# A change to a kernel

A Trainium2 kernel in raw Bass. Each change is traced through the code before it is run; then its result is given, and at the end why.

## The inputs

From the reference program:

~~~python
D_MODEL = 2048
BATCH = 1
SEQ = 256
DEPTH = 1
CHUNK = 64
M_HEADS = 4
M_QK_DIM = 128
M_V_DIM = 256
M_CONV = 4
A_HEADS = 8
A_HEAD_DIM = 128
A_PAST_CHUNKS = 8
A_MAX_REL = 128
D_FF = 5632
FFN_CONV = 3
EPS = 1e-6
NEG = -1e30
M_QK = M_HEADS * M_QK_DIM
M_V = M_HEADS * M_V_DIM
A_W = A_HEADS * A_HEAD_DIM
SPLITS = (M_QK, M_QK, M_V, M_V, M_HEADS, M_HEADS, A_W, A_W, A_W, D_MODEL, D_MODEL)
PROJ_WIDTH = sum(SPLITS)
kernel_name = "hybrid_mlstm_chunkattn_convffn"
_drawn_inputs = setup_inputs
def setup_inputs(seed: int = 0) -> dict:
    key = jax.random.key(seed)
    ks = jax.random.split(key, 24)
    f32 = jnp.float32
    def nrm(k, shape, scale):
        return jax.random.normal(k, shape, f32) * scale
    return {
        "x": nrm(ks[0], (BATCH, SEQ, D_MODEL), 1.0),
        "norm_mix": 1.0 + nrm(ks[1], (DEPTH, D_MODEL), 0.02),
        "w_in": nrm(ks[2], (DEPTH, D_MODEL, PROJ_WIDTH), D_MODEL ** -0.5),
        "conv_qk_w": nrm(ks[3], (DEPTH, M_CONV, 2 * M_QK), M_CONV ** -0.5),
        "conv_qk_b": nrm(ks[4], (DEPTH, 2 * M_QK), 0.02),
        "b_igate": nrm(ks[5], (DEPTH, M_HEADS), 0.1),
        "b_fgate": jnp.linspace(3.0, 6.0, M_HEADS, dtype=f32)[None, :] + nrm(ks[6], (DEPTH, M_HEADS), 0.1),
        "m_norm": 1.0 + nrm(ks[7], (DEPTH, M_V), 0.02),
        "rel_bias": nrm(ks[8], (DEPTH, A_HEADS, 2 * A_MAX_REL + 1), 0.5),
        "gate_bias": nrm(ks[9], (DEPTH, 2, D_MODEL), 0.02),
        "w_branch_m": nrm(ks[10], (DEPTH, M_V, D_MODEL), M_V ** -0.5),
        "w_branch_a": nrm(ks[11], (DEPTH, A_W, D_MODEL), A_W ** -0.5),
        "w_out": nrm(ks[12], (DEPTH, D_MODEL, D_MODEL), D_MODEL ** -0.5),
        "norm_ffn": 1.0 + nrm(ks[13], (DEPTH, D_MODEL), 0.02),
        "w_up": nrm(ks[14], (DEPTH, D_MODEL, 2 * D_FF), D_MODEL ** -0.5),
        "conv_ffn_w": nrm(ks[15], (DEPTH, FFN_CONV, D_FF), FFN_CONV ** -0.5),
        "conv_ffn_b": nrm(ks[16], (DEPTH, D_FF), 0.02),
        "w_down": nrm(ks[17], (DEPTH, D_FF, D_MODEL), D_FF ** -0.5),
        "norm_final": 1.0 + nrm(ks[18], (D_MODEL,), 0.02),
    }
def setup_inputs(seed=0):
    import zlib
    import numpy as np
    out = dict(_drawn_inputs(seed))
    spreads = {}
    factors = {'norm_mix': 4.713,
     'conv_qk_b': 64.0,
     'b_igate': 200.0,
     'm_norm': 22.757,
     'gate_bias': 8.0,
     'norm_ffn': 10.454,
     'conv_ffn_b': 15.061,
     'norm_final': 22.861}
    for name, (base, spread) in spreads.items():
        noise = np.random.default_rng([zlib.crc32(name.encode()), seed]).standard_normal(out[name].shape)
        drawn = base * np.exp(spread * noise) if base else spread * noise
        out[name] = __import__('jax').numpy.asarray(drawn.astype(out[name].dtype))
    for name, factor in factors.items():
        out[name] = (out[name] * factor).astype(out[name].dtype)
    return out
~~~

## The kernel

This version passes the check below. Parts that the changes do not touch are left out, as marked.

~~~python
from contextlib import ExitStack
import concourse.bass as bass
from concourse import mybir
F32 = mybir.dt.float32
F32R = mybir.dt.float32r
BF16 = mybir.dt.bfloat16
ALU = mybir.AluOpType
ACT = mybir.ActivationFunctionType
AX_X = mybir.AxisListType.X
P = 128
CHUNK = 64
EPS = 1e-6
BIG = 1e30
COLS = 256
TILE_K = 8
AHEAD = 2
HALF_K = TILE_K // 2
RAW_SLOTS = 4
HALF_SLOTS = 2 * AHEAD
WARM_UP = 26
class OwnSteps:
    def __init__(self, eng, sem):
        self.eng, self.sem, self.base, self.count = eng, sem, 0, 0
    def add(self, ins):
        ins.then_inc(self.sem, 1)
        self.count += 1
    def settle(self):
        self.eng.wait_ge(self.sem, self.base + self.count)
    def enter(self, i, per):
        self.loop_base, self.per = self.base + self.count, per
        self.base, self.count = self.loop_base + i * per, 0
    def leave(self, times):
        assert self.count == self.per, (self.count, self.per)
        self.base, self.count = self.loop_base + times * self.per, 0
def hybrid_block(nc, x, norm_mix, w_in, conv_qk_w, conv_qk_b, b_igate, b_fgate, m_norm, rel_bias, gate_bias,
                 w_branch_m, w_branch_a, w_out, norm_ffn, w_up, conv_ffn_w, conv_ffn_b, w_down, norm_final, out):
    _, S, D = x.shape
    D_FF = w_down.shape[1]
    M_H = b_igate.shape[1]
    M_V = m_norm.shape[1]
    M_QK = conv_qk_w.shape[2] // 2
    DK, DV = M_QK // M_H, M_V // M_H
    A_H = rel_bias.shape[1]
    A_W = w_branch_a.shape[1]
    DH = A_W // A_H
    REL = rel_bias.shape[2]
    A_MAX_REL = REL // 2
    TT = S // P
    KD, KV, KF = D // P, M_V // P, D_FF // P
# ... lines 50 to 58 left out
    DOWN_TILES = [TILE_K] * (KF // TILE_K) + [KF % TILE_K]
    NDT = len(DOWN_TILES)
    M_IT, A_IT, G_IT, B_IT, O_IT, U_IT, D_IT = 2, A_H // 2, 2, 4, 4, D_FF // COLS, 4
# ... lines 62 to 67 left out
    LAST_TILE, LAST_GROUP = t, g
    A_GATES = 3 * A_IT
    def place(name, i):
        t0, g0, tiles, groups = seg[name]
        return t0 + i * tiles, g0 + i * groups
    tpad = nc.dram_tensor("tpad_scratch", (A_H, 3 * P), F32, kind="Internal")
    x2_dram = nc.dram_tensor("x2_scratch", (P, KD * S), F32, kind="Internal").ap()
    with ExitStack() as ctx:
        def sb(name, shape, dt=F32):
            return ctx.enter_context(nc.sbuf_tensor(name, shape, dt))
        def sem(name):
            return ctx.enter_context(nc.semaphore(name))
        def region(kib, *sets):
            made = []
            for one in sets:
                with ExitStack() as s:
                    made += [s.enter_context(nc.sbuf_tensor(n, shape, dt)) for n, shape, dt in one]
            ctx.enter_context(nc.sbuf_tensor(f"hold_{made[0].name}", [P, kib * 256], F32))
            return made
# ... lines 87 to 116 left out
        x_rows, wif_raw, wif_parts, x_again, x_stage = (named[n] for n in ("x_rows", "wif_raw", "wif_parts", "x_again", "x_stage"))
# ... lines 118 to 132 left out
        vec = sb("vec", [P, P + 4 * KF])
        small = sb("small", [P, 32 + TT * M_H])
        ccol = small[:, 32:32 + TT * M_H]
        main = ctx.enter_context(nc.psum_tensor("main", [P, 2, 2, 512], F32))
        aux = ctx.enter_context(nc.psum_tensor("aux", [P, 4, 512], F32))
        def row_bank(f):
            return aux[:, f, :] if f < 4 else main[:, f // 2 - 2, f % 2, :]
        x_in = [sem(f"x_in{k}") for k in range(2 * TT)]
        w_loaded = [sem(f"w_loaded{k}") for k in range(RAW_SLOTS)]
        mix_in, vec_in, wif_in, rel_in, tpad_out, hankel_in = (
            sem(n) for n in ("mix_in", "vec_in", "wif_in", "rel_in", "tpad_out", "hankel_in"))
        x3_in, rows_stored = (sem(n) for n in ("x3_in", "rows_stored"))
        x_again_in = [sem(f"x_again_in{k}") for k in range(2)]
        x2_stored = [sem(f"x2_stored{k}") for k in range(2)]
        hi_ready, lo_ready, half_used, low_copied, group_summed = (
            sem(n) for n in ("hi_ready", "lo_ready", "half_used", "low_copied", "group_summed"))
        pool_const, wif_hi, wif_lo, vec_t, vec_ready, rel_pad = (
            sem(n) for n in ("pool_const", "wif_hi", "wif_lo", "vec_t", "vec_ready", "rel_pad"))
        x_sq, x_ss, x_rms, x_r, x_scaled_first, x_scaled_later, x_turned, h_hi, h_lo, wif_placed = (
            sem(n) for n in ("x_sq", "x_ss", "x_rms", "x_r", "x_scaled_first", "x_scaled_later", "x_turned", "h_hi",
                            "h_lo", "wif_placed"))
        if_done, if_low, z_ready, log_term, c_row_ready, c_turned, c_ready, bias_ready = (
            sem(n) for n in ("if_done", "if_low", "z_ready", "log_term", "c_row_ready", "c_turned", "c_ready",
                            "bias_ready"))
        first_tap, conv_done, mqk_ready, mqk_done, decay_ready, mprob_ready, mnum_done, floor_ready = (
            sem(n) for n in ("first_tap", "conv_done", "mqk_ready", "mqk_done", "decay_ready", "mprob_ready",
                            "mnum_done", "floor_ready"))
        h_ready, hsq_ready, mss_done, mrms_ready, mo_ready, hm_ready, hm_hi, hm_lo, eps_ready, inv_ready, hsq_summed = (
            sem(n) for n in ("h_ready", "hsq_ready", "mss_done", "mrms_ready", "mo_ready", "hm_ready", "hm_hi", "hm_lo",
                            "eps_ready", "inv_ready", "hsq_summed"))
        a_scored, a_max, a_exp, a_prob, a_turned, a_copied, a_out, ha_hi, ha_lo, gate_done = (
            sem(n) for n in ("a_scored", "a_max", "a_exp", "a_prob", "a_turned", "a_copied", "a_out", "ha_hi", "ha_lo",
                            "gate_done"))
        merged_ready, merged_hi, merged_lo, xs_copied, x2_sq, h2_hi, h2_lo, acc_ready, ss_done, rms_ready, r_ready = (
            sem(n) for n in ("merged_ready", "merged_hi", "merged_lo", "xs_copied", "x2_sq", "h2_hi", "h2_lo",
                            "acc_ready", "ss_done", "rms_ready", "r_ready"))
        u_scaled, u_tap, u_conv, u_act, u_silu_done, act_hi, act_lo = (
            sem(n) for n in ("u_scaled", "u_tap", "u_conv", "u_act", "u_silu_done", "act_hi", "act_lo"))
        xt_done, x2_ready = sem("xt_done"), sem("x2_ready")
        x3_ready, x3_sq, x3_final, fin_ss, fin_rms, fin_r, rows_turned, rows_a, rows_v = (
            sem(n) for n in ("x3_ready", "x3_sq", "x3_final", "fin_ss", "fin_rms", "fin_r", "rows_turned", "rows_a",
                            "rows_v"))
        act_own, dve_own, pool_own = sem("act_own"), sem("dve_own"), sem("pool_own")
        V_MIX, V_FFN, V_FIN, V_CW, V_CB, V_MN, V_GB = 0, 16, 32, 48, 80, 88, 96
        V_UW, V_UB = P, P + 3 * KF
        def vcol(c):
            return vec[:, bass.ds(c, 1)]
        def turn_bank(k):
            return (main[:, 1, k % 6, :] if k % 6 < 2 else aux[:, k % 6 - 2, :])[:, 0:S]
        block = ctx.enter_context(nc.Block())
        def tile_rows(j_in_seg, name):
            return DOWN_TILES[j_in_seg % NDT] if name == "D" else TILE_K
        @block.sync
        def _(sp):
            xr = x[0].rearrange("(t p) d -> p t d", p=P)
            sp.dma_start(vec_rows[V_MIX:V_MIX + KD, 0, :], norm_mix[0].rearrange("(r p) -> r p", p=P)).then_inc(mix_in, 16)
            for k in range(2 * TT):
                tt, half = k % 2, slice(k // 2 * (D // 2), (k // 2 + 1) * (D // 2))
                sp.dma_start(x_rows[:, tt, half], xr[:, tt, half]).then_inc(x_in[k], 16)
            def load(n, j, w, k0, kn, col):
                if not (isinstance(n, int) and n < RAW_SLOTS):
                    sp.wait_ge(lo_ready, 2 * (n - RAW_SLOTS + 1))
                src = w[0, k0 * P:(k0 + kn) * P, bass.ds(col, COLS)].rearrange("(k p) c -> p k c", p=P)
                sp.dma_start(raw[:, j % RAW_SLOTS, 0:kn, :], src).then_inc(w_loaded[j % RAW_SLOTS], 16)
            def load_group(n, j, w, col, count=2):
                for k in range(count):
                    load(n + k, j + k, w, k * TILE_K, TILE_K, col)
            def load_vectors():
                for r0, ap in ((V_FFN, norm_ffn[0].rearrange("(r p) -> r p", p=P)),
                               (V_FIN, norm_final.rearrange("(r p) -> r p", p=P)),
                               (V_CW, conv_qk_w[0].rearrange("k (r p) -> (k r) p", p=P)),
                               (V_CB, conv_qk_b[0].rearrange("(r p) -> r p", p=P)), (V_MN, m_norm[0].rearrange("(r p) -> r p", p=P)),
                               (V_GB, gate_bias[0].rearrange("k (r p) -> (k r) p", p=P))):
                    sp.dma_start(vec_rows[r0:r0 + ap.shape[0], 0, :], ap).then_inc(vec_in, 16)
                cw = conv_ffn_w[0].rearrange("k (r p) -> (k r) p", p=P)
                sp.dma_start(vec_rows[0:2 * KF, 1, :], cw[0:2 * KF, :]).then_inc(vec_in, 16)
                sp.dma_start(vec_rows[0:KF, 2, :], cw[2 * KF:3 * KF, :]).then_inc(vec_in, 16)
                sp.dma_start(vec_rows[KF:2 * KF, 2, :], conv_ffn_b[0].rearrange("(r p) -> r p", p=P)).then_inc(vec_in, 16)
# ... lines 211 to 247 left out
            for f in range(8):
                tt, q = f % 2, f // 2
                sp.wait_ge(rows_a if f % 2 == 0 else rows_v, f // 2 + 1)
                sp.dma_start(outr[:, tt, q * 512:(q + 1) * 512], rows_out[:, tt, q * 512:(q + 1) * 512]).then_inc(rows_stored, 16)
            sp.wait_ge(rows_stored, 8 * 16)
        @block.gpsimd
        def _(pool):
# ... lines 255 to 257 left out
            nc.gpsimd.affine_select(out=ident[:], in_=ident[:], compare_op=ALU.not_equal, fill=1.0, base=0,
                                    pattern=[[-1, P]], channel_multiplier=1).then_inc(pool_const, 1)
            own.add(nc.gpsimd.memset(wif_raw[:], 0.0))
            own.settle()
            wi = w_in[0].rearrange("(k p) c -> p k c", p=P)
            with nc.allow_non_contiguous_dma(reason="four columns of each gate"):
                pool.dma_start(wif_raw[:, :, 0:2 * M_H], wi[:, :, offset["mi"]:offset["mi"] + 2 * M_H]).then_inc(wif_in, 16)
                pool.dma_start(if_bias[0:M_H, 0:1], b_igate.rearrange("a h -> h a")).then_inc(wif_in, 16)
                pool.dma_start(if_bias[32:32 + M_H, 0:1], b_fgate.rearrange("a h -> h a")).then_inc(wif_in, 16)
            pool.dma_start(rel_rows[:, 0:REL], rel_bias[0]).then_inc(rel_in, 16)
            for buf, value in ((future, 0.0), (ident_half, 0.0), (pick, 0.0), (ones, 1.0)):
                own.add(nc.gpsimd.memset(buf[:], value))
            own.settle()
            nc.gpsimd.affine_select(out=future[:], in_=future[:], compare_op=ALU.is_ge, fill=BIG, base=0,
                                    pattern=[[1, P]], channel_multiplier=-1).then_inc(pool_const, 1)
            nc.gpsimd.affine_select(out=ident_half[:], in_=ident_half[:], compare_op=ALU.not_equal, fill=1.0, base=0,
                                    pattern=[[-1, P]], channel_multiplier=1).then_inc(pool_const, 1)
            nc.gpsimd.affine_select(out=pick[:], in_=pick[:], compare_op=ALU.not_equal, fill=1.0, base=0,
                                    pattern=[[-1, M_H], [0, P]], channel_multiplier=1).then_inc(pool_const, 1)
            pool.wait_ge(x_r, 1)
            for q in range(1, 4):
                for tt in range(TT):
                    piece = x_rows[:, tt, q * (D // 4):(q + 1) * (D // 4)]
                    nc.gpsimd.tensor_scalar(piece, piece, small[:, 4 + tt:5 + tt], None, ALU.mult).then_inc(x_scaled_later, 1)
            pool.wait_ge(wif_in, 3 * 16)
            nc.gpsimd.tensor_copy(wif_raw[:, :, 32:32 + M_H], wif_raw[:, :, M_H:2 * M_H]).then_inc(wif_placed, 1)
            pool.wait_ge(rel_pad, 1)
            pool.dma_start(tpad.ap(), rel_rows[:]).then_inc(tpad_out, 16)
            pool.wait_ge(tpad_out, 16)
            pool.wait_ge(x_turned, KD)
            pool.wait_ge(wif_lo, 1)
            for b in range(2):
                src = bass.AP(tensor=tpad, offset=1 + P * b, ap=[[1, P], [3 * P, A_H], [1, P]])
                pool.dma_start(hankel[:, :, b, :], src).then_inc(hankel_in, 16)
            pool.wait_ge(hankel_in, 32)
            for part, b in ((0, 0), (1, 1), (2, 0)):
                own.add(nc.gpsimd.tensor_copy(bias_qk[:, :, part * P:(part + 1) * P], hankel[:, :, b, ::-1]))
            own.settle()
            for part in (0, 2):
                nc.gpsimd.memset(bias_qk[0:CHUNK, :, part * P + CHUNK:(part + 1) * P], -BIG).then_inc(bias_ready, 1)
            for i in range(M_IT):
                for h in range(2):
                    pool.wait_ge(hsq_ready, 2 * i + h + 1)
                    nc.gpsimd.tensor_tensor(hsq[:, h, 0], hsq[:, h, 0], hsq[:, h, 1], ALU.add).then_inc(hsq_summed, 1)
                for h in range(2):
                    pool.wait_ge(inv_ready, i + 1)
                    own.add(nc.gpsimd.tensor_tensor(hval[:, h], hval[:, h], inv[:, h:h + 1, :].to_broadcast([P, 2, S]), ALU.mult))
                    own.settle()
                    pool.wait_ge(mo_ready, 2 * i + h + 1)
                    nc.gpsimd.tensor_tensor(hm_values[:, 4 * i + 2 * h:4 * i + 2 * h + 2, 0:S], hval[:, h],
                                            mo_sum[:, h], ALU.mult).then_inc(hm_ready, 1)
            for half in range(2):
                pool.wait_ge(merged_ready, (half + 1) * B_IT)
                for tt in range(TT):
                    pool.dma_start(x_again[:, half * B_IT:(half + 1) * B_IT, tt, :],
                                   x[0, tt * P:(tt + 1) * P, half * (D // 2):(half + 1) * (D // 2)].rearrange(
                                       "p (m c) -> p m c", c=COLS)).then_inc(x_again_in[half], 16)
            with pool.Fori(0, O_IT) as i:
                for c in range(2):
                    pool.wait_ge(x2_ready, 2 * i + c + 1)
                    pool.dma_start(x2_dram[:, bass.ds((2 * i + c) * 2 * S, 2 * S)],
                                   sums[:, c].rearrange("p a s -> p (a s)")).then_inc(x2_stored[c], 16)
            for c in range(2):
                pool.wait_ge(x2_stored[c], O_IT * 16)
            pool.wait_ge(half_used, 2 * seg["D"][0])
            pool.dma_start(x3[:].rearrange("p k s -> p (k s)"), x2_dram).then_inc(x3_in, 16)
        @block.scalar
        def _(act):
            own = OwnSteps(act, act_own)
            A = nc.scalar.activation
            def ahead(name, i, j):
                t0, _, tiles, _ = seg[name]
                slot, kh = (j + AHEAD) % RAW_SLOTS, tile_rows(j + AHEAD, name) // 2
                act.wait_ge(w_loaded[slot], 16 * ((t0 + j + AHEAD) // RAW_SLOTS + 1) + i * (16 * tiles // RAW_SLOTS))
                for f in range(2):
                    act.wait_ge(half_used, 2 * (t0 + j) + f + 1 + i * (2 * tiles))
                    A(parts[:, (2 * j + f) % HALF_SLOTS, 0:kh, 0, :], raw[:, slot, f * kh:(f + 1) * kh, :],
                      ACT.Copy).then_inc(hi_ready, 1)
            def copy_low(name, i, c, last_j, scale=1.0):
                t0, g0, tiles, groups = seg[name]
                act.wait_ge(half_used, 2 * (t0 + last_j + 1) + i * (2 * tiles))
                A(lows[:, c % 2], main[:, c % 2, :, S:2 * S], ACT.Copy, scale=scale).then_inc(low_copied, 1)
            def summed(name, i, c):
                _, g0, _, groups = seg[name]
                act.wait_ge(group_summed, g0 + c + 1 + i * groups)
            act.wait_ge(eps_ready, 1)
            own.add(A(small[:, 30:31], small[:, 31:32], ACT.Sqrt))
            for k in range(2 * TT):
                tt, half = k % 2, slice(k // 2 * (D // 2), (k // 2 + 1) * (D // 2))
                act.wait_ge(x_in[k], 16)
                if k >= 2:
                    act.wait_ge(x_sq, k - 1)
                A(junk[:, tt * (D // 2):(tt + 1) * (D // 2)], x_rows[:, tt, half], ACT.Square,
                  accum_out=small[:, k:k + 1]).then_inc(x_sq, 1)
            act.wait_ge(x_ss, 1)
            A(small[:, 6:8], small[:, 4:6], ACT.Sqrt, bias=small[:, 31:32], scale=1.0 / D).then_inc(x_rms, 1)
            act.wait_ge(vec_t, 1)
            A(vec[:, V_MIX:V_MIX + KD], aux[:, 3, 0:KD], ACT.Copy).then_inc(vec_ready, 1)
            act.wait_ge(vec_ready, 1)
            for q in range(4):
                for k in range(4 * q, 4 * q + 4):
                    act.wait_ge(x_turned, k + 1)
                    A(h_parts[:, k, 0:S], turn_bank(k), ACT.Copy, scale=vcol(V_MIX + k)).then_inc(h_hi, 1)
                j, f = q // 2, q % 2
                if f == 0:
                    act.wait_ge(w_loaded[j], 16)
                A(parts[:, q, :, 0, :], raw[:, j, f * HALF_K:(f + 1) * HALF_K], ACT.Copy).then_inc(hi_ready, 1)
            act.wait_ge(wif_placed, 1)
            A(wif_parts[:, :, 0, :], wif_raw[:], ACT.Copy).then_inc(wif_hi, 1)
            def gates_low():
                act.wait_ge(if_done, 1)
                own.add(A(if_low_sb[:, 0, :], aux[0:64, 0, S:2 * S], ACT.Copy))
                A(if_low_sb[:, 1, :], aux[64:128, 0, 0:S], ACT.Copy).then_inc(if_low, 1)
            def gates_log():
                act.wait_ge(z_ready, 1)
                own.add(A(abs_row[:], z_row[:], ACT.Abs))
                own.settle()
                own.add(A(log_row[:], abs_row[:], ACT.Exp, scale=-1.0))
                own.settle()
                A(log_row[:], log_row[:], ACT.Ln, bias=1.0).then_inc(log_term, 1)
            def turn_c():
                act.wait_ge(c_turned, 1)
                A(ccol, aux[:, 1, 0:TT * M_H], ACT.Copy).then_inc(c_ready, 1)
            for i in range(M_IT):
                def first_taps(which):
                    summed("M", i, which)
                    for c in range(2):
                        ch = M_H * which + 2 * i + c
                        A(conv_out[:, c, :], conv_in[:, c, 4:4 + S], ACT.Identity, scale=vcol(V_CW + 3 * 8 + ch),
                          bias=vcol(V_CB + ch)).then_inc(first_tap, 1)
                def conv_silu(which):
                    act.wait_ge(conv_done, 2 * i + which + 1)
                    A((mq, mk)[which][:], conv_out[:], ACT.Silu).then_inc(mqk_ready, 1)
                def decays():
                    for h in range(2):
                        act.wait_ge(mqk_done, 2 * i + h + 1)
                        hd = 2 * i + h
                        own.add(A(decay[:, h, 0:S], aux[:, 2 + h, 0:S], ACT.Exp, bias=ccol[:, hd:hd + 1], scale=-1.0))
                        A(decay[:, h, S:S + P], aux[:, 2 + h, S:S + P], ACT.Exp, bias=ccol[:, M_H + hd:M_H + hd + 1],
                          scale=-1.0).then_inc(decay_ready, 1)
                ahead("M", i, 0)
                ahead("M", i, 1)
                copy_low("M", i, 0, 1)
                if i == 0:
                    act.wait_ge(vec_t, 2)
                    A(vec[:, KD:P + 4 * KF], aux[:, 3, KD:P + 4 * KF], ACT.Copy).then_inc(vec_ready, 1)
                    act.wait_ge(vec_ready, 2)
                first_taps(0)
# ... lines 406 to 426 left out
                for h in range(2):
                    act.wait_ge(mnum_done, 2 * i + h + 1)
                    if i:
                        act.wait_ge(hm_ready, M_H // 2)
                    A(inv[:, h, :], aux[:, 2 + h, S:2 * S], ACT.Exp, scale=-1.0).then_inc(floor_ready, 1)
                for h in range(2):
                    act.wait_ge(h_ready, 2 * i + h + 1)
# ... lines 434 to 440 left out
                A(inv[:], aux[:, 2, :].rearrange("p (h s) -> p h s", h=2), ACT.Sqrt, bias=small[:, 31:32],
                  scale=1.0 / DV).then_inc(mrms_ready, 1)
                ahead("M", i, 11)
                copy_low("M", i, 5, 11)
                summed("M", i, 5)
                A(mo_sum[:, 1], mo_sum[:, 1], ACT.Sigmoid).then_inc(mo_ready, 1)
            def gate(name, i, c, index):
                summed(name, i, c)
                for k in range(2):
                    A(gates[:, bass.ds(2 * index + k, 1), :], sums[:, 0, k:k + 1, :], ACT.Sigmoid,
                      bias=vcol(2 * index + k + V_GB)).then_inc(gate_done, 1)
            with act.Fori(0, A_IT) as i:
# ... lines 453 to 457 left out
                for h in range(2):
                    act.wait_ge(a_max, 2 * i + h + 1)
                    A(scores[:, h, 0:P], scores[:, h, 0:P], ACT.Exp, bias=small[:, 8 + 2 * h:9 + 2 * h],
                      accum_out=small[:, 12 + 2 * h:13 + 2 * h]).then_inc(a_exp, 1)
                    A(scores[:, h, P:3 * P], scores[:, h, P:3 * P], ACT.Exp, bias=small[:, 9 + 2 * h:10 + 2 * h],
                      accum_out=small[:, 13 + 2 * h:14 + 2 * h]).then_inc(a_exp, 1)
                ahead("A", i, 7)
                copy_low("A", i, 3, 7)
# ... lines 466 to 468 left out
                for h in range(2):
                    act.wait_ge(a_turned, 2 * i + h + 1)
                    A(probs_t[:, h], aux[:, 2 + h, 0:3 * P], ACT.Copy).then_inc(a_copied, 1)
                ahead("A", i, 9)
                copy_low("A", i, 4, 9)
                gate("A", i, 4, 3 * i + 1)
                ahead("A", i, 10)
                act.wait_ge(a_out, i + 1)
                A(ha_parts[:, bass.ds(2 * i, 2), 0:S], aux[:, 0, :].rearrange("p (h s) -> p h s", h=2), ACT.Copy).then_inc(ha_hi, 1)
                ahead("A", i, 11)
                copy_low("A", i, 5, 11)
                gate("A", i, 5, 3 * i + 2)
            with act.Fori(0, G_IT) as i:
                for c in range(2):
                    ahead("G", i, 2 * c)
                    for k in range(2):
                        both, values = (buf[:, bass.ds(4 * i + 2 * c + k, 1), :] for buf in (hm_parts, hm_values))
                        A(both[:, :, S:2 * S], values[:, :, 0:S], ACT.Copy,
                          scale=vcol(4 * i + 2 * c + k + V_MN)).then_inc(hm_hi, 1)
                    ahead("G", i, 2 * c + 1)
                    copy_low("G", i, c, 2 * c + 1)
                    gate("G", i, c, 2 * i + c + A_GATES)
            act.wait_ge(ha_lo, A_IT)
            with act.Fori(0, B_IT) as i:
                for c in range(2):
# ... lines 494 to 497 left out
                    act.wait_ge(merged_ready, 2 * i + c + 1)
                    A(merged_parts[:, bass.ds(4 * i + 2 * c, 2), 0:S], sums[:, 0], ACT.Copy).then_inc(merged_hi, 1)
            act.wait_ge(x_again_in[0], TT * 16)
            with act.Fori(0, O_IT) as i:
                for c in range(2):
                    A(x_stage[:].rearrange("p t (o c) -> p o t c", o=1), x_again[:, bass.ds(2 * i + c, 1), :, :], ACT.Copy).then_inc(xs_copied, 1)
                    ahead("O", i, 2 * c)
                    ahead("O", i, 2 * c + 1)
                    copy_low("O", i, c, 2 * c + 1)
                    act.wait_ge(x2_ready, 2 * i + c + 1)
                    for k in range(2):
                        A(h_parts[:, bass.ds(4 * i + 2 * c + k, 1), 0:S], sums[:, c, k:k + 1, :], ACT.Copy,
                          scale=vcol(4 * i + 2 * c + k + V_FFN)).then_inc(h2_hi, 1)
                    A(squares[:], sums[:, c], ACT.Square).then_inc(x2_sq, 1)
                act.wait_ge(x_again_in[1], TT * 16)
            def up(i, first):
                ahead("U", i, 0)
                ahead("U", i, 1)
                if first:
                    act.wait_ge(ss_done, 1)
                    A(r_bc[:], aux[:, 0, 0:S], ACT.Sqrt, bias=small[:, 31:32], scale=1.0 / D).then_inc(rms_ready, 1)
                copy_low("U", i, 0, 1)
                for k in range(2):
# ... lines 521 to 528 left out
                act.wait_ge(u_act, i + 1)
                A(act_parts[:, bass.ds(2 * i, 2), 0:S], sums[:, 1], ACT.Copy).then_inc(act_hi, 1)
            up(0, True)
            with act.Fori(1, U_IT) as i:
                up(i, False)
            def down(i, last):
                for c in range(2):
                    for k in range(NDT):
                        j = NDT * c + k
                        if not (last and j >= 2 * NDT - AHEAD):
                            ahead("D", i, j)
                    copy_low("D", i, c, NDT * (c + 1) - 1)
                    act.wait_ge(x3_ready, 2 * i + c + 1)
                    A(squares[:], x3[:, bass.ds(4 * i + 2 * c, 2), :], ACT.Square).then_inc(x3_sq, 1)
# ... lines 543 to 545 left out
            act.wait_ge(fin_ss, 1)
            A(small[:, 2:4], row_bank(7)[:, 0:TT], ACT.Sqrt, bias=small[:, 31:32], scale=1.0 / D).then_inc(fin_rms, 1)
            act.wait_ge(fin_r, 1)
            for f in range(0, 8, 2):
                tt, q = f % 2, f // 2
                act.wait_ge(rows_turned, f + 1)
                A(rows_out[:, tt, q * 512:(q + 1) * 512], row_bank(f), ACT.Copy, scale=small[:, 4 + tt:5 + tt]).then_inc(rows_a, 1)
        @block.vector
        def _(dve):
            own = OwnSteps(dve, dve_own)
            V = nc.vector
            def ahead(name, i, j):
                t0, _, tiles, _ = seg[name]
                slot, kh = (j + AHEAD) % RAW_SLOTS, tile_rows(j + AHEAD, name) // 2
                for f in range(2):
                    dve.wait_ge(hi_ready, 2 * (t0 + j + AHEAD) + f + 1 + i * (2 * tiles))
                    place = parts[:, (2 * j + f) % HALF_SLOTS, 0:kh]
                    V.tensor_tensor(place[:, :, 1, :], raw[:, slot, f * kh:(f + 1) * kh, :],
                                    place[:, :, 0, :].bitcast(F32), ALU.subtract).then_inc(lo_ready, 1)
            def add_group(name, i, c, dst, scale=1.0):
                _, g0, _, groups = seg[name]
                dve.wait_ge(low_copied, g0 + c + 1 + i * groups)
                V.scalar_tensor_tensor(dst, main[:, c % 2, :, 0:S], scale, lows[:, c % 2], ALU.mult, ALU.add).then_inc(group_summed, 1)
            def summed(name, i, c):
                _, g0, _, groups = seg[name]
                dve.wait_ge(group_summed, g0 + c + 1 + i * groups)
            V.memset(small[:, 31:32], EPS).then_inc(eps_ready, 1)
            own.add(V.memset(acc[:], 0.0))
            own.add(V.memset(conv_in[:, :, 0:4], 0.0))
            dve.wait_ge(x_sq, 2 * TT)
            V.tensor_tensor(small[:, 4:6], small[:, 0:2], small[:, 2:4], ALU.add).then_inc(x_ss, 1)
            dve.wait_ge(x_rms, 1)
            V.reciprocal(small[:, 4:6], small[:, 6:8]).then_inc(x_r, 1)
            dve.wait_ge(x_r, 1)
            for tt in range(TT):
                piece = x_rows[:, tt, 0:D // 4]
                V.tensor_scalar(piece, piece, small[:, 4 + tt:5 + tt], None, ALU.mult).then_inc(x_scaled_first, 1)
            for q in range(4):
                for k in range(4 * q, 4 * q + 4):
                    dve.wait_ge(h_hi, k + 1)
                    V.scalar_tensor_tensor(h_parts[:, k, S:2 * S], turn_bank(k), vcol(V_MIX + k),
                                           h_parts[:, k, 0:S].bitcast(F32), ALU.mult, ALU.subtract).then_inc(h_lo, 1)
                dve.wait_ge(hi_ready, q + 1)
                V.tensor_tensor(parts[:, q, :, 1, :], raw[:, q // 2, (q % 2) * HALF_K:(q % 2 + 1) * HALF_K],
                                parts[:, q, :, 0, :].bitcast(F32), ALU.subtract).then_inc(lo_ready, 1)
            dve.wait_ge(wif_hi, 1)
            V.tensor_tensor(wif_parts[:, :, 1, :], wif_raw[:], wif_parts[:, :, 0, :].bitcast(F32), ALU.subtract).then_inc(wif_lo, 1)
            dve.wait_ge(rel_in, 16)
            V.tensor_copy(rel_rows[:, REL:3 * P],
                          rel_rows[:, REL - 1:REL].to_broadcast([A_H, 3 * P - REL])).then_inc(rel_pad, 1)
            def gate_rows():
                dve.wait_ge(if_low, 1)
                own.add(V.tensor_tensor(if_sum[:], aux[0:64, 0, 0:S], if_low_sb[:, 0, :], ALU.add))
                own.settle()
                own.add(V.tensor_tensor(if_sum[:], if_sum[:], if_low_sb[:, 1, :], ALU.add))
                own.settle()
                own.add(V.tensor_scalar(li_row[:], if_sum[0:M_H, :], if_bias[0:M_H, 0:1], None, ALU.add))
                V.tensor_scalar(z_row[:], if_sum[32:32 + M_H, :], if_bias[32:32 + M_H, 0:1], None, ALU.add).then_inc(z_ready, 1)
            def running_rows():
                dve.wait_ge(log_term, 1)
                own.add(V.scalar_tensor_tensor(z_row[:], z_row[:], 0.0, log_row[:], ALU.min, ALU.subtract))
                own.settle()
                dve.wait_ge(pool_const, 4)
                own.add(V.tensor_tensor_scan(abs_row[:], ones[0:M_H, :], z_row[:], 0.0, ALU.mult, ALU.add))
                own.settle()
                V.tensor_tensor(li_row[:], li_row[:], abs_row[:], ALU.subtract).then_inc(c_row_ready, 1)
                dve.wait_ge(c_row_ready, 1)
                own.add(V.tensor_tensor_scan(g_row[:], li_row[:], li_row[:], -3e38, ALU.max, ALU.max))
                own.settle()
                V.tensor_tensor(m_row[:], abs_row[:], g_row[:], ALU.add).then_inc(c_row_ready, 1)
            for i in range(M_IT):
# ... lines 617 to 643 left out
                for h in range(2):
                    dve.wait_ge(decay_ready, 2 * i + h + 1)
                    V.scalar_tensor_tensor(mprobs[:, h], aux[:, h, 0:3 * P], DK ** -0.5, decay[:, h], ALU.mult,
                                           ALU.mult).then_inc(mprob_ready, 1)
                ahead("M", i, 7)
                add_group("M", i, 3, mv[:, :, DV:2 * DV])
                ahead("M", i, 8)
                for h in range(2):
# ... lines 652 to 660 left out
                    V.tensor_tensor(hval[:, h], aux[:, h, :].rearrange("p (v s) -> p v s", v=2),
                                    inv[:, h:h + 1, :].to_broadcast([P, 2, S]), ALU.mult).then_inc(h_ready, 1)
                ahead("M", i, 9)
                if i:
# ... lines 665 to 671 left out
            with dve.Fori(0, A_IT) as i:
# ... lines 673 to 679 left out
                for h in range(2):
# ... lines 681 to 687 left out
                    V.tensor_scalar(small[:, 8 + 2 * h:10 + 2 * h], small[:, 16 + 2 * h:18 + 2 * h], -1.0, None,
                                    ALU.mult).then_inc(a_max, 1)
                for h in range(2):
                    dve.wait_ge(a_exp, 4 * i + 2 * h + 2)
# ... lines 692 to 694 left out
                    V.tensor_scalar(scores[:, h, P:3 * P], scores[:, h, P:3 * P], small[:, 21 + 2 * h:22 + 2 * h], None,
                                    ALU.mult).then_inc(a_prob, 1)
                for c in range(2):
                    ahead("A", i, 7 + 2 * c)
# ... lines 699 to 707 left out
            with dve.Fori(0, G_IT) as i:
                for c in range(2):
                    ahead("G", i, 2 * c)
                    for k in range(2):
                        dve.wait_ge(hm_hi, 4 * i + 2 * c + k + 1)
                        both, values = (buf[:, bass.ds(4 * i + 2 * c + k, 1), :] for buf in (hm_parts, hm_values))
                        V.scalar_tensor_tensor(both[:, :, 0:S], values[:, :, 0:S], vcol(4 * i + 2 * c + k + V_MN),
                                               both[:, :, S:2 * S].bitcast(F32), ALU.mult, ALU.subtract).then_inc(hm_lo, 1)
                    ahead("G", i, 2 * c + 1)
                    add_group("G", i, c, sums[:, 0])
            dve.wait_ge(gate_done, 2 * KD)
            with dve.Fori(0, B_IT) as i:
                own.enter(i, 4)
# ... lines 721 to 733 left out
            with dve.Fori(0, O_IT) as i:
                for c in range(2):
# ... lines 736 to 743 left out
                    for k in range(2):
                        dve.wait_ge(h2_hi, 4 * i + 2 * c + k + 1)
                        dst = h_parts[:, bass.ds(4 * i + 2 * c + k, 1), :]
                        V.scalar_tensor_tensor(dst[:, :, S:2 * S], sums[:, c, k:k + 1, :], vcol(4 * i + 2 * c + k + V_FFN),
                                               dst[:, :, 0:S].bitcast(F32), ALU.mult, ALU.subtract).then_inc(h2_lo, 1)
                    dve.wait_ge(x2_sq, 2 * i + c + 1)
                    V.tensor_tensor(acc[:], acc[:], squares[:], ALU.add).then_inc(acc_ready, 1)
# ... lines 751 to 756 left out
            def up(i, first):
# ... lines 758 to 765 left out
                summed("U", i, 0)
                V.tensor_tensor(u_conv_in[:, :, 2:2 + S], sums[:, 0], r_two, ALU.mult).then_inc(u_scaled, 1)
                for c in range(2):
                    dve.wait_ge(u_tap, 2 * i + c + 1)
# ... lines 770 to 772 left out
                for c in range(2):
                    V.scalar_tensor_tensor(u_conv_out[:, c, :], u_conv_in[:, c, 0:S], vcol(2 * i + c + V_UW),
                                           u_conv_out[:, c, :], ALU.mult, ALU.add).then_inc(u_conv, 1)
                ahead("U", i, 2)
                dve.wait_ge(u_conv, 2 * i + 2)
# ... lines 778 to 782 left out
                dve.wait_ge(u_silu_done, i + 1)
                V.tensor_tensor(sums[:, 1], sums[:, 1], u_silu[:], ALU.mult).then_inc(u_act, 1)
                dve.wait_ge(act_hi, i + 1)
                dst = act_parts[:, bass.ds(2 * i, 2), :]
# ... lines 787 to 793 left out
            def down(i, last):
                for c in range(2):
# ... lines 796 to 808 left out
                    for k in range(2):
                        one = x3[:, bass.ds(4 * i + 2 * c + k, 1), :]
                        V.tensor_scalar(one, one, vcol(4 * i + 2 * c + k + V_FIN), None, ALU.mult).then_inc(x3_final, 1)
            with dve.Fori(0, D_IT - 1) as i:
                own.enter(i, 2)
# ... lines 814 to 816 left out
            dve.wait_ge(fin_rms, 1)
            V.reciprocal(small[:, 4:6], small[:, 2:4]).then_inc(fin_r, 1)
            dve.wait_ge(fin_r, 1)
            for f in range(1, 8, 2):
                tt, q = f % 2, f // 2
                dve.wait_ge(rows_turned, f + 1)
                V.tensor_scalar(rows_out[:, tt, q * 512:(q + 1) * 512], row_bank(f), small[:, 4 + tt:5 + tt], None,
                                ALU.mult).then_inc(rows_v, 1)
        @block.tensor
        def _(pe):
            mm = nc.tensor.matmul
            def multiply(name, i, j, moving, k0, first, last, rows_so_far=None, high=0):
                t0, g0, tiles, groups = seg[name]
                hi = slice(high, high + S)
                kh, c = tile_rows(j, name) // 2, group_of(name, j)
                for f in range(2):
                    pe.wait_ge(lo_ready, 2 * (t0 + j) + f + 1 + i * (2 * tiles))
                    if rows_so_far:
                        rows_so_far(k0 + (f + 1) * kh)
                    if f == 0 and first and not (isinstance(i, int) and g0 + c - 1 + i * groups <= 0):
                        pe.wait_ge(group_summed, g0 + c - 1 + i * groups)
                    for k in range(kh):
                        for b in range(2):
                            w = parts[:, (2 * j + f) % HALF_SLOTS, k, :, b * P:(b + 1) * P]
                            start, stop = first and f == 0 and k == 0, last and f == 1 and k == kh - 1
                            bank, move = main[:, c % 2, b, :], moving[:, k0 + f * kh + k, :]
                            if stop:
                                mm(bank[:, hi], w[:, 1, :], move[:, hi], start=False, stop=False)
                                ins = mm(bank, w[:, 0, :], move, start=start, stop=True)
                            else:
                                mm(bank, w[:, 0, :], move, start=start, stop=False)
                                ins = mm(bank[:, hi], w[:, 1, :], move[:, hi], start=False, stop=False)
                    ins.then_inc(half_used, 1)
            def multiply_rows(name, i, j, k0, first, last):
                t0, g0, tiles, groups = seg[name]
                c = group_of(name, j)
                for f in range(2):
# ... lines 854 to 856 left out
                    for k in range(HALF_K):
                        kk = k0 + f * HALF_K + k
                        for b in range(TT):
# ... lines 860 to 865 left out
                            else:
                                mm(bank, hi, w, start=first and f == 0 and k == 0, stop=False)
                                ins = mm(bank[:, 0:COLS], lo, w[:, 0:COLS], start=False, stop=False)
                    ins.then_inc(half_used, 1)
            def group_of(name, j):
                return j // NDT if name == "D" else j if name == "B" else j // 2
            def project(name, i, c, moving=None):
                for k in range(2):
                    if moving is None:
                        multiply_rows(name, i, 2 * c + k, k * TILE_K, k == 0, k == 1)
                    else:
                        multiply(name, i, 2 * c + k, moving, k * TILE_K, k == 0, k == 1)
            pe.wait_ge(pool_const, 1)
            for _ in range(WARM_UP):
                mm(aux[:, 2, 0:P], ident[:], ident[:], start=True, stop=True)
            pe.wait_ge(mix_in, 16)
            nc.tensor.transpose(aux[:, 3, 0:KD], vec_rows[V_MIX:V_MIX + KD, 0, :], ident[0:KD, 0:KD]).then_inc(vec_t, 1)
            def turn(ks):
                for k in ks:
                    if k == 5:
                        pe.wait_ge(vec_ready, 1)
                    if k >= 6:
                        pe.wait_ge(h_lo, k - 5)
                    if k % 4 == 0 and k:
                        pe.wait_ge(x_scaled_later, k // 4 * TT)
                    for tt in range(TT):
                        ins = nc.tensor.transpose(turn_bank(k)[:, tt * P:(tt + 1) * P], x_rows[:, tt, k * P:(k + 1) * P], ident[:])
                    ins.then_inc(x_turned, 1)
            pe.wait_ge(x_scaled_first, TT)
            turn(range(0, 8))
            for i in range(M_IT):
                if i == 0:
                    def follow(ready):
                        if ready > HALF_K:
                            turn(range(ready, min(ready + HALF_K, KD)) if ready >= 2 * HALF_K else range(0))
                        pe.wait_ge(h_lo, ready)
                    multiply("M", 0, 0, h_parts, 0, True, False, follow)
                    multiply("M", 0, 1, h_parts, TILE_K, False, True, follow)
                    pe.wait_ge(vec_in, 9 * 16)
                    nc.tensor.transpose(aux[:, 3, 0:P], vec_rows[:, 0, :], ident[:])
                    nc.tensor.transpose(aux[:, 3, P:P + 2 * KF], vec_rows[0:2 * KF, 1, :], ident[0:2 * KF, 0:2 * KF])
                    nc.tensor.transpose(aux[:, 3, P + 2 * KF:P + 4 * KF], vec_rows[0:2 * KF, 2, :],
                                        ident[0:2 * KF, 0:2 * KF]).then_inc(vec_t, 1)
                    pe.wait_ge(wif_lo, 1)
                    for k in range(KD):
                        ins = mm(aux[:, 0, :], wif_parts[:, k].rearrange("p a c -> p (a c)"), h_parts[:, k, :],
                                 start=k == 0, stop=k == KD - 1)
                    ins.then_inc(if_done, 1)
                else:
                    project("M", i, 0, h_parts)
                project("M", i, 1, h_parts)
                project("M", i, 2)
                multiply_rows("M", i, 6, 0, True, False)
# ... lines 919 to 993 left out
            with pe.Fori(0, O_IT) as i:
                for c in range(2):
# ... lines 996 to 1006 left out
                    ins.then_inc(xt_done, 1)
            pe.wait_ge(h2_lo, KD // 2)
            multiply("U", 0, 0, h_parts, 0, True, False)
            pe.wait_ge(h2_lo, KD)
            multiply("U", 0, 1, h_parts, TILE_K, False, True)
            pe.wait_ge(acc_ready, 2 * O_IT)
# ... lines 1013 to 1025 left out
            def turn_rows(f):
                tt, q = f % 2, f // 2
                for c in range(4):
                    ins = nc.tensor.transpose(row_bank(f)[:, c * P:(c + 1) * P], x3[:, 4 * q + c, tt * P:(tt + 1) * P], ident[:])
                ins.then_inc(rows_turned, 1)
            pe.wait_ge(x3_final, KD - 2)
            for f in range(6):
                turn_rows(f)
# ... lines 1034 to 1037 left out
            ins.then_inc(fin_ss, 1)
            pe.wait_ge(x3_final, KD)
            turn_rows(6)
            pe.wait_ge(fin_rms, 1)
            turn_rows(7)
_INS = ["x", "norm_mix", "w_in", "conv_qk_w", "conv_qk_b", "b_igate", "b_fgate", "m_norm", "rel_bias", "gate_bias",
        "w_branch_m", "w_branch_a", "w_out", "norm_ffn", "w_up", "conv_ffn_w", "conv_ffn_b", "w_down", "norm_final"]
def kernel(**inputs):
# ... lines 1046 to 1051 left out
    for name in _INS:
        a = _np.ascontiguousarray(inputs[name])
        arrays[f"in_{name}_dram"] = a
        args.append(nc.dram_tensor(f"in_{name}_dram", a.shape, _mybir.dt.from_np(a.dtype), kind="ExternalInput").ap())
    shape = arrays["in_x_dram"].shape
    args.append(nc.dram_tensor("out_0_dram", shape, _mybir.dt.float32, kind="ExternalOutput").ap())
# ... lines 1058 to 1061 left out
~~~

## The check

Each version is built for the chip and then run in the instruction-level simulator with its race detector on. The run must end, and the outputs must be finite and agree with the reference within bounds. A version can fail by a data race, a semaphore race, a deadlock, NaN or inf, wrong values, a read of memory that it has not written, or a refusal by the build. The simulator fills memory that was never written with NaN and refuses most reads of bytes that still belong to an earlier tile. The race detector takes semaphore waits and drains, with what follows from them, as order. Queue order serves between TensorE's matmuls and transposes, except in the row-tile case below; on another engine it does not order a compute instruction's write after an earlier compute instruction's read, whatever the distance. It also counts as data races, when nothing orders them, two engines on one PSUM bank and 32-partition quadrant, reads included; two matmuls from different row tiles of one tiling mode into one bank and quadrant; and two Pool instructions in which different Q7 cores both read or both write the same 16 partitions, the cores being counted from each operand's start partition. A wait on an engine's compute instruction covers its earlier compute instructions. Most reads of SBUF or PSUM bytes last written under another tensor's name are refused, padding included.

## Change 1, to the kernel above

~~~diff
--- before.py
+++ after.py
@@ -148,8 +148,8 @@
             sem(n) for n in ("hi_ready", "lo_ready", "half_used", "low_copied", "group_summed"))
         pool_const, wif_hi, wif_lo, vec_t, vec_ready, rel_pad = (
             sem(n) for n in ("pool_const", "wif_hi", "wif_lo", "vec_t", "vec_ready", "rel_pad"))
-        x_sq, x_ss, x_rms, x_r, x_scaled_first, x_scaled_later, x_turned, h_hi, h_lo, wif_placed = (
-            sem(n) for n in ("x_sq", "x_ss", "x_rms", "x_r", "x_scaled_first", "x_scaled_later", "x_turned", "h_hi",
+        x_sq, x_ss, x_rms, x_r, x_scaled_a, x_scaled_v, x_turned, h_hi, h_lo, wif_placed = (
+            sem(n) for n in ("x_sq", "x_ss", "x_rms", "x_r", "x_scaled_a", "x_scaled_v", "x_turned", "h_hi",
                             "h_lo", "wif_placed"))
         if_done, if_low, z_ready, log_term, c_row_ready, c_turned, c_ready, bias_ready = (
             sem(n) for n in ("if_done", "if_low", "z_ready", "log_term", "c_row_ready", "c_turned", "c_ready",
@@ -178,7 +178,10 @@
         def vcol(c):
             return vec[:, bass.ds(c, 1)]
         def turn_bank(k):
-            return (main[:, 1, k % 6, :] if k % 6 < 2 else aux[:, k % 6 - 2, :])[:, 0:S]
+            bank = k // 2 % 6
+            return (main[:, 1, bank, :] if bank < 2 else aux[:, bank - 2, :])[:, k % 2 * S:(k % 2 + 1) * S]
+        def x_piece(q, tt):
+            return x_rows[:, tt, q * (D // 4):(q + 1) * (D // 4)]
         block = ctx.enter_context(nc.Block())
         def tile_rows(j_in_seg, name):
             return DOWN_TILES[j_in_seg % NDT] if name == "D" else TILE_K
@@ -274,11 +277,6 @@
                                     pattern=[[-1, P]], channel_multiplier=1).then_inc(pool_const, 1)
             nc.gpsimd.affine_select(out=pick[:], in_=pick[:], compare_op=ALU.not_equal, fill=1.0, base=0,
                                     pattern=[[-1, M_H], [0, P]], channel_multiplier=1).then_inc(pool_const, 1)
-            pool.wait_ge(x_r, 1)
-            for q in range(1, 4):
-                for tt in range(TT):
-                    piece = x_rows[:, tt, q * (D // 4):(q + 1) * (D // 4)]
-                    nc.gpsimd.tensor_scalar(piece, piece, small[:, 4 + tt:5 + tt], None, ALU.mult).then_inc(x_scaled_later, 1)
             pool.wait_ge(wif_in, 3 * 16)
             nc.gpsimd.tensor_copy(wif_raw[:, :, 32:32 + M_H], wif_raw[:, :, M_H:2 * M_H]).then_inc(wif_placed, 1)
             pool.wait_ge(rel_pad, 1)
@@ -353,10 +351,17 @@
             A(small[:, 6:8], small[:, 4:6], ACT.Sqrt, bias=small[:, 31:32], scale=1.0 / D).then_inc(x_rms, 1)
             act.wait_ge(vec_t, 1)
             A(vec[:, V_MIX:V_MIX + KD], aux[:, 3, 0:KD], ACT.Copy).then_inc(vec_ready, 1)
+            act.wait_ge(x_r, 1)
+            def scale_x(*quarters):
+                for q in quarters:
+                    A(x_piece(q, 1), x_piece(q, 1), ACT.Copy, scale=small[:, 5:6]).then_inc(x_scaled_a, 1)
+            scale_x(0, 1)
             act.wait_ge(vec_ready, 1)
             for q in range(4):
+                if q == 1:
+                    scale_x(2, 3)
                 for k in range(4 * q, 4 * q + 4):
-                    act.wait_ge(x_turned, k + 1)
+                    act.wait_ge(x_turned, k // 2 * 2 + 2)
                     A(h_parts[:, k, 0:S], turn_bank(k), ACT.Copy, scale=vcol(V_MIX + k)).then_inc(h_hi, 1)
                 j, f = q // 2, q % 2
                 if f == 0:
@@ -577,12 +582,15 @@
             dve.wait_ge(x_rms, 1)
             V.reciprocal(small[:, 4:6], small[:, 6:8]).then_inc(x_r, 1)
             dve.wait_ge(x_r, 1)
-            for tt in range(TT):
-                piece = x_rows[:, tt, 0:D // 4]
-                V.tensor_scalar(piece, piece, small[:, 4 + tt:5 + tt], None, ALU.mult).then_inc(x_scaled_first, 1)
+            def scale_x(*quarters):
+                for q in quarters:
+                    V.tensor_scalar(x_piece(q, 0), x_piece(q, 0), small[:, 4:5], None, ALU.mult).then_inc(x_scaled_v, 1)
+            scale_x(0, 1)
             for q in range(4):
+                if q == 1:
+                    scale_x(2, 3)
                 for k in range(4 * q, 4 * q + 4):
-                    dve.wait_ge(h_hi, k + 1)
+                    dve.wait_ge(h_hi, k // 2 * 2 + 2)
                     V.scalar_tensor_tensor(h_parts[:, k, S:2 * S], turn_bank(k), vcol(V_MIX + k),
                                            h_parts[:, k, 0:S].bitcast(F32), ALU.mult, ALU.subtract).then_inc(h_lo, 1)
                 dve.wait_ge(hi_ready, q + 1)
@@ -882,22 +890,22 @@
             nc.tensor.transpose(aux[:, 3, 0:KD], vec_rows[V_MIX:V_MIX + KD, 0, :], ident[0:KD, 0:KD]).then_inc(vec_t, 1)
             def turn(ks):
                 for k in ks:
-                    if k == 5:
+                    if k == 10:
                         pe.wait_ge(vec_ready, 1)
-                    if k >= 6:
-                        pe.wait_ge(h_lo, k - 5)
-                    if k % 4 == 0 and k:
-                        pe.wait_ge(x_scaled_later, k // 4 * TT)
+                    if k >= 12:
+                        pe.wait_ge(h_lo, k // 2 * 2 - 10)
+                    if k % 4 == 0:
+                        pe.wait_ge(x_scaled_a, k // 4 + 1)
+                        pe.wait_ge(x_scaled_v, k // 4 + 1)
                     for tt in range(TT):
                         ins = nc.tensor.transpose(turn_bank(k)[:, tt * P:(tt + 1) * P], x_rows[:, tt, k * P:(k + 1) * P], ident[:])
                     ins.then_inc(x_turned, 1)
-            pe.wait_ge(x_scaled_first, TT)
             turn(range(0, 8))
             for i in range(M_IT):
                 if i == 0:
                     def follow(ready):
-                        if ready > HALF_K:
-                            turn(range(ready, min(ready + HALF_K, KD)) if ready >= 2 * HALF_K else range(0))
+                        if ready == 2 * HALF_K:
+                            turn(range(8, KD))
                         pe.wait_ge(h_lo, ready)
                     multiply("M", 0, 0, h_parts, 0, True, False, follow)
                     multiply("M", 0, 1, h_parts, TILE_K, False, True, follow)
~~~

### Trace

1. The diff, hunk by hunk.
 - Semaphores `x_scaled_first`, `x_scaled_later` become `x_scaled_a`, `x_scaled_v`; the number is unchanged.
 - `turn_bank(k)` now takes bank `k // 2 % 6` and column half `k % 2`. `x_piece(q, tt)` is new.
 - Pool: `wait_ge(x_r, 1)` and six `tensor_scalar` on `x_rows` are removed.
 - ACT: waits `x_r`, scales the tt=1 pieces in place (quarters 0,1, then 2,3 at q == 1), and waits `x_turned` by pair.
 - DVE: scales tt=0 pieces on the same plan, and waits `h_hi` by pair.
 - PE: `turn` has new waits, the `x_scaled_first` wait goes, and `follow` turns 8 to 15 at once when `ready == 8`.

2. Bank map with S = 256. k=0,1 use main[1,0]; 2,3 main[1,1]; 4,5 aux 0; 6,7 aux 1; 8,9 aux 2; 10,11 aux 3; 12,13 main[1,0]; 14,15 main[1,1]. Columns are 0:256 or 256:512, so each pair fills one 512-word bank exactly. In bounds.

3. Scaling, by count. ACT gives `x_scaled_a` 1,2 early and 3,4 at q == 1; DVE does the same on `x_scaled_v`. PE waits `k // 4 + 1`: 1 at k=0, 2 at k=4, 3 at k=8, 4 at k=12. Quarter q holds D/4 = 512 columns, which are k = 4q..4q+3. Each transpose reads tt=0 and tt=1, and both waits precede it. Each semaphore has one incrementing engine. Closed.

4. Are the scalars right? `accum_out=small[:, k:k + 1]` with tt = k % 2 puts tt=0 in columns 0 and 2, and tt=1 in 1 and 3. `small[:, 0:2]` + `small[:, 2:4]` gives column 4 for tt=0 and 5 for tt=1. ACT uses 5:6 on tt=1 and DVE 4:5 on tt=0. ACT waits `x_r` after `V.reciprocal`, and DVE has `dve.wait_ge(x_r, 1)`. A Copy with a `[P, 1]` scale is legal; the Trainium skill's ScalarE page allows bias and scale as per-partition pointers.

5. Does ACT overwrite `x_rows` while its own earlier Squares still read? Queue order would not cover a write after a read. The Squares increment `x_sq`; DVE does `wait_ge(x_sq, 2 * TT)`, all four, before `x_ss`; ACT waits `x_ss` and later `x_r`. All four reads are complete. DVE has the same wait on its own queue. The input DMAs are covered because ACT waited each `x_in[k]` before its Square. The two engines write disjoint tt rows. Closed by semaphores.

6. Does ACT or DVE touch a bank that PE writes? ACT for k waits `x_turned >= k // 2 * 2 + 2`: 2 for k=0 and 1, 6 for 4 and 5, 16 for 14 and 15. So both halves of a pair are written before ACT reads. DVE waits the same number on `h_hi`, so both ACT reads of the bank are complete before DVE's first. For k=0: ACT copies k=0,1 (h_hi 2), then DVE reads main[1,0] while ACT is on main[1,1]. No shared bank at once, where the former per-k wait would have allowed one.

7. Bank reuse by PE. k=12 and 13 wait `h_lo >= 12 - 10 = 2`: DVE has read k=0 and 1, and ACT earlier still. k=14 and 15 wait 4, covering k=2,3 in main[1,1]. k=8,9 go into aux 2, written before only by the warm-up matmuls of PE itself, with no row tile difference. k=10 goes into aux 3, where ACT reads `aux[:, 3, 0:KD]`; PE waits `vec_ready` 1 at k == 10. k=4..7 enter banks nobody used. Closed.

8. Do written-bits matter with two k in one bank? Each transpose overwrites its own 128 columns; a clear touches bits, not data, per the Trainium skill's PSUM page, and nothing accumulates in these banks meanwhile. The first group accumulates in `main[:, 0, b]`, which is separate.

9. Who next uses these banks? `multiply` with j=1, f=1 calls `follow(16)`, waiting `h_lo` 16, so all ACT and DVE reads are over. Only afterwards come the transposes into aux 3, the gate matmul into `aux[:, 0, :]`, and `project("M", 0, 1)` into main[1]. The last skips its `group_summed` wait (0 + 1 - 1 = 0), but `h_lo` 16 already stands. Closed.

10. Data reads of `h_parts`. `follow` is called with ready = 4, 8, 12, 16. At 4 it waits `h_lo` 4; at 8 it turns 8..15, then waits 8; at 12 and 16 it only waits. Each matmul half reads k below ready. Every k is turned once: 0..7, then 8..15.

11. Can this deadlock?
 - Start: `vec_t` 1 needs only `mix_in` and `pool_const`, before any turn, so ACT passes it and reaches `x_r`, which DVE reaches once ACT's `x_rms` has come. Scaling 0,1 precedes ACT's `vec_ready` wait, and PE turns 0..7.
 - q=0: ACT copies k 0..3, waits `w_loaded[0]` and raises hi_ready 1; DVE needs h_hi 4 and hi_ready 1. Then each engine scales 2,3, with no wait.
 - Middle: PE's half 1 waits lo_ready 2, which DVE gives after q=1, needing h_hi 8 and x_turned 8. Both exist. The scalings are already past.
 - `turn(8..15)`: x_scaled 3 and 4 are met, vec_ready 1 is met, h_lo 2 and 4 are met. ACT at k=8 wants x_turned 10, which PE supplies without needing ACT's next step.
 - Last: k=15 wants x_turned 16, then h_hi 16 and h_lo 16. `w_loaded[1]` is a first load with no gate. No cycle.

12. What went with the Pool block? Its `x_r` wait guarded only `small` and `x_rows`. The next Pool work is the `wif_raw` copy, with `wif_in` 48 covering the loads; the memset was settled before. The hankel load still waits `x_turned` KD and `wif_lo`, so x_rows' last use, writes included, remains ahead of it. The Pool neighbours now are the `pick` select and this copy, on different buffers. `pool_const` counts stay at 4.

13. `vec` reads: ACT waits `vec_ready` 1 before its first `vcol`; DVE inherits it through `h_hi`. `small[:, 4:6]` is next written by the final reciprocal after `fin_rms`, far behind chained semaphores: PE got `x_scaled_a` 4 before x_turned 16.

14. Uses of the old names in omitted lines cannot be seen; no printed line still uses them.

15. Weighing: no fault found. The riskiest new access is PE writing k=12,13 over main[1,0], which two engines read in halves; it is closed by `pe.wait_ge(h_lo, k // 2 * 2 - 10)` together with the pairwise `h_hi` wait. In-place scaling on ACT is closed by the `x_sq` to `x_ss` chain. The forecast is a pass.

Verdict before the run: it passes the check (chance of passing: 93 in 100).

### Result

The version passed the check.

## Why change 1 passed

A near version failed with a data race:

~~~text
PsumBankConflict: PSUM bank conflict (core 0): PE WRITE(main) and the earlier Activation READ(main) both use PSUM bank 2, partitions 0-31, and nothing orders them: the earlier instruction is Activation instruction #10 and engine PE is only synchronized with Activation instructions through #9.
Prior Instruction I-740 : ACT Activation wait:S[x_turned]>=1 out=[dt.float32r@h_parts_set:[[8192, 128], [1, 256]]] in=[dt.float32@main_set+1024:[[2048, 128], [1, 256]], 0, dt.float32@vec_set:[[304, 128], [1, 1]], 0] func=ActivationFunctionType.Copy  update:S[h_hi]++1
[cut]
~~~

From that version to this one:

~~~diff
--- before.py
+++ after.py
@@ -179,6 +179,6 @@
             return vec[:, bass.ds(c, 1)]
         def turn_bank(k):
-            half = slice(k // 6 % 2 * S, (k // 6 % 2 + 1) * S)
-            return (main[:, 1, k % 6, :] if k % 6 < 2 else aux[:, k % 6 - 2, :])[:, half]
+            bank = k // 2 % 6
+            return (main[:, 1, bank, :] if bank < 2 else aux[:, bank - 2, :])[:, k % 2 * S:(k % 2 + 1) * S]
         def x_piece(q, tt):
             return x_rows[:, tt, q * (D // 4):(q + 1) * (D // 4)]
@@ -362,5 +362,5 @@
                     scale_x(2, 3)
                 for k in range(4 * q, 4 * q + 4):
-                    act.wait_ge(x_turned, k + 1)
+                    act.wait_ge(x_turned, k // 2 * 2 + 2)
                     A(h_parts[:, k, 0:S], turn_bank(k), ACT.Copy, scale=vcol(V_MIX + k)).then_inc(h_hi, 1)
                 j, f = q // 2, q % 2
@@ -591,5 +591,5 @@
                     scale_x(2, 3)
                 for k in range(4 * q, 4 * q + 4):
-                    dve.wait_ge(h_hi, k + 1)
+                    dve.wait_ge(h_hi, k // 2 * 2 + 2)
                     V.scalar_tensor_tensor(h_parts[:, k, S:2 * S], turn_bank(k), vcol(V_MIX + k),
                                            h_parts[:, k, 0:S].bitcast(F32), ALU.mult, ALU.subtract).then_inc(h_lo, 1)
@@ -891,8 +891,8 @@
             def turn(ks):
                 for k in ks:
-                    if k == 5:
+                    if k == 10:
                         pe.wait_ge(vec_ready, 1)
                     if k >= 12:
-                        pe.wait_ge(h_lo, k - 11)
+                        pe.wait_ge(h_lo, k // 2 * 2 - 10)
                     if k % 4 == 0:
                         pe.wait_ge(x_scaled_a, k // 4 + 1)
~~~

With two column halves per bank, a PSUM bank is shared by two values of k. The skill's PSUM page and the check both forbid PE writing one bank and quadrant while another engine reads it, even at disjoint columns.

The near version paired k with k + 6: its `half` slice put k=0 and k=6 in `main[:, 1, 0, :]`. ACT read k=0 after only `x_turned` >= 1, and the first `h_lo` wait inside `turn` came at k=12; `follow` waits on `h_lo` too, but only after `turn(range(0, 8))`. The message names that ACT read, `main_set+1024`, bank 2, waiting `S[x_turned]>=1`. The PE write is not named, but the code leaves only the k=6 transposes: ACT's instruction #9 is its second scaling, which PE awaits at k=4, and k=6 is the next turn into that bank, with nothing to order it after the read.

The passing version pairs neighbours through `k // 2 % 6`. ACT waits `k // 2 * 2 + 2`, which is 2 for k=0 and 1, so both halves are written before the first read. DVE waits the same number on `h_hi`, so ACT has left the bank before DVE enters. Reuse comes first at k=12, with `pe.wait_ge(h_lo, k // 2 * 2 - 10)`: 2 for k=12 and 13, 4 for k=14 and 15. Aux bank 3, first written by these turns at k=10, is covered by `vec_ready` >= 1.

The old kernel used one half per bank and waited `h_lo` from k=6.

The trace in hindsight. The forecast was right. Steps 6 and 7 decided it: the pairwise waits of 2, 6 and 16 and the reuse waits of 2 and 4 recount correctly. Step 5's chain, `x_sq` 4 to `x_ss` to `x_r`, orders the in-place scaling after the Squares. Step 14 left a doubt over old semaphore names in lines left out, and step 13's account of `small[:, 4:6]` also passes over such lines. The pass settles the names, since the build succeeded, and shows no race in the simulator on `small`. The pass says nothing of the chip.

To carry over. When a change packs two transposes into one PSUM bank, list which indices share each bank, and check that any two engines' accesses to one bank and 32-partition quadrant are ordered, reads included and disjoint columns included: here every reader waits for all writes of the bank's pair, DVE also waits for ACT's reads, and every rewrite waits for all reads.
